# A change to a kernel

A Trainium2 kernel in raw Bass. Each change is traced through the code before it is run; then its result is given, and at the end why.

## The inputs

From the reference program:

~~~python
D_MODEL = 2048
BATCH = 1
SEQ = 256
DEPTH = 1
N_META = 16
SSM_WIDTH = D_MODEL // 2
SSM_GROUP = 16
SSM_GROUPS = SSM_WIDTH // SSM_GROUP
SSM_STATE = 64
DT_MIN = 1e-3
DT_MAX = 1e-1
HEAD_DIM = 128
N_HEADS = (D_MODEL // 2) // HEAD_DIM
N_KV_HEADS = 2
ATTN_WIDTH = N_HEADS * HEAD_DIM
KV_WIDTH = N_KV_HEADS * HEAD_DIM
WINDOW = 128
BLOCK = 128
N_BRANCH = 2
IN_COLS = SSM_WIDTH + ATTN_WIDTH + 2 * KV_WIDTH + N_BRANCH * D_MODEL
PEER_HEADS = 8
PEER_KEYS = 128
PEER_N_EXPERTS = PEER_KEYS * PEER_KEYS
PEER_QDIM = 256
PEER_TOPK = 16
PEER_TOKEN_BLOCK = 256
NORM_EPS = 1e-6
NEG_INF = -1e30
kernel_name = "hybrid_s5_swa_peer_encoder"
_drawn_inputs = setup_inputs
def setup_inputs(seed: int = 0) -> dict:
    key = jax.random.key(seed)
    ks = jax.random.split(key, 28)
    f32 = jnp.float32
    def nrm(k, shape, scale):
        return jax.random.normal(k, shape, f32) * scale
    G, P, C = SSM_GROUPS, SSM_STATE, SSM_GROUP
    n = jnp.arange(P, dtype=f32)
    return {
        "x": nrm(ks[0], (BATCH, SEQ, D_MODEL), 1.0),
        "meta_tokens": nrm(ks[1], (N_META, D_MODEL), 1.0),
        "norm_mix": 1.0 + nrm(ks[2], (DEPTH, D_MODEL), 0.05),
        "w_in": nrm(ks[3], (DEPTH, D_MODEL, IN_COLS), D_MODEL ** -0.5),
        "b_gate": nrm(ks[4], (DEPTH, N_BRANCH * D_MODEL), 0.02),
        "ssm_lam_re": -0.5 + nrm(ks[5], (DEPTH, 2, G, P), 0.01),
        "ssm_lam_im": math.pi * n + nrm(ks[6], (DEPTH, 2, G, P), 0.01),
        "ssm_log_dt": jax.random.uniform(ks[7], (DEPTH, 2, G), f32, math.log(DT_MIN), math.log(DT_MAX)),
        "ssm_b_re": nrm(ks[8], (DEPTH, 2, G, P, C), (2.0 * C) ** -0.5),
        "ssm_b_im": nrm(ks[9], (DEPTH, 2, G, P, C), (2.0 * C) ** -0.5),
        "ssm_c_re": nrm(ks[10], (DEPTH, 2, G, C, P), 0.5),
        "ssm_c_im": nrm(ks[11], (DEPTH, 2, G, C, P), 0.5),
        "ssm_d": nrm(ks[12], (DEPTH, SSM_WIDTH), 1.0),
        "ssm_w_glu": nrm(ks[13], (DEPTH, SSM_WIDTH, SSM_WIDTH), SSM_WIDTH ** -0.5),
        "ssm_b_glu": nrm(ks[14], (DEPTH, SSM_WIDTH), 0.02),
        "attn_sink": nrm(ks[15], (DEPTH, N_HEADS), 1.0),
        "w_proj_ssm": nrm(ks[16], (DEPTH, SSM_WIDTH, D_MODEL), SSM_WIDTH ** -0.5),
        "w_proj_attn": nrm(ks[17], (DEPTH, ATTN_WIDTH, D_MODEL), ATTN_WIDTH ** -0.5),
        "w_out": nrm(ks[18], (DEPTH, D_MODEL, D_MODEL), D_MODEL ** -0.5),
        "norm_ffn": 1.0 + nrm(ks[19], (DEPTH, D_MODEL), 0.05),
        "peer_w_q": nrm(ks[20], (DEPTH, D_MODEL, PEER_HEADS * PEER_QDIM), D_MODEL ** -0.5),
        "peer_k1": nrm(ks[21], (DEPTH, PEER_HEADS, PEER_KEYS, PEER_QDIM // 2), (PEER_QDIM // 2) ** -0.5),
        "peer_k2": nrm(ks[22], (DEPTH, PEER_HEADS, PEER_KEYS, PEER_QDIM // 2), (PEER_QDIM // 2) ** -0.5),
        "peer_u": nrm(ks[23], (DEPTH, PEER_N_EXPERTS, D_MODEL), D_MODEL ** -0.5),
        "peer_v": nrm(ks[24], (DEPTH, PEER_N_EXPERTS, D_MODEL), 0.5),
        "norm_final": 1.0 + nrm(ks[25], (D_MODEL,), 0.05),
    }
def setup_inputs(seed=0):
    import zlib
    import numpy as np
    out = dict(_drawn_inputs(seed))
    spreads = {}
    factors = {'b_gate': 5.237, 'ssm_lam_re': 6.799, 'ssm_b_glu': 5.101, 'attn_sink': 5.299}
    for name, (base, spread) in spreads.items():
        noise = np.random.default_rng([zlib.crc32(name.encode()), seed]).standard_normal(out[name].shape)
        drawn = base * np.exp(spread * noise) if base else spread * noise
        out[name] = __import__('jax').numpy.asarray(drawn.astype(out[name].dtype))
    for name, factor in factors.items():
        out[name] = (out[name] * factor).astype(out[name].dtype)
    return out
~~~

## The kernel

This version passes the check below. Parts that the changes do not touch are left out, as marked.

~~~python
from contextlib import ExitStack
import concourse.bass as bass
from concourse import mybir
import numpy as np
F32 = mybir.dt.float32
F32R = mybir.dt.float32r
U32 = mybir.dt.uint32
ALU = mybir.AluOpType
ACT = mybir.ActivationFunctionType
AX_X = mybir.AxisListType.X
P = 128
D = 2048
KT = D // P
META, SEQ = 16, 256
L = META + SEQ
TT = SEQ // P
SSM_W, GROUPS, GC, ST = 1024, 64, 16, 64
CT = SSM_W // P
NST = 2 * GROUPS * ST // P
SPC = NST // CT
HEADS, KVH, HD = 8, 2, 128
WINDOW = 128
GATES = 2 * D // P
PH, NK, TOPK = 8, 128, 16
EPS = 1e-6
RING = 4
# ... lines 27 to 30 left out
UV = 4
W_UK, W_V, W_Q, W_GATE, W_GLU, W_PROJ, W_OUT, W_PQ, W_END = 0, 10, 12, 20, 52, 56, 72, 88, 104
COLS, _at = {}, 0
# ... lines 34 to 36 left out
    COLS[_name] = (_at, _at + _n)
    _at += _n
NPAR = _at
# ... lines 40 to 42 left out
KEPT = SEQ // 2 + 1
WHOLE = 6
EARLY = 2
TO_ML = 1212
TURN = 3
# ... lines 48 to 53 stand in the diff
    with top:
        def sem(name):
            return top.enter_context(nc.semaphore(name))
        def sbt(stack, name, shape, dt=F32):
            return stack.enter_context(nc.sbuf_tensor(name, shape, dt))
        def over(*tensors):
            with ExitStack() as its:
                got = [sbt(its, name, shape, F32R) for name, shape in tensors]
            return got
        prm = sbt(top, "prm", [P, NPAR])
# ... lines 64 to 66 left out
        ring = sbt(top, "ring", [P, RING, D])
        hLx, = over(("hLx", [P, KT, SEQ]))
        xn = sbt(top, "xn", [P, TT, D])
        wh1, = over(("wh1", [P, 2, D]))
        ybH, yaH = over(("ybH", [P, HEADS, SEQ]), ("yaH", [P, CT, SEQ]))
        hs2 = sbt(top, "hs2", [P, TT, D])
        st = sbt(top, "st", [P, 16])
# ... lines 74 to 84 left out
        _, wh3 = over(("to_wh3", [P, 6 * D - (KT * L + 10 * L + KVH * HD + (HEADS + CT) * SEQ)]), ("wh3", [P, 2, D]))
# ... lines 86 to 143 left out
        exp_ = ExitStack()
        uv = sbt(exp_, "uv", [P, UV, 2, D])
        h2T = sbt(exp_, "h2T", [P, KT, SEQ])
        keyt = sbt(exp_, "keyt", [P, PH, 2, NK])
        gfin_q = sbt(exp_, "gfin_q", [P, 512])
        eid = sbt(exp_, "eid", [P, PAIRS, 2 * TOPK], U32)
        eidT = sbt(exp_, "eidT", [P, PAIRS, 2 * TOPK], U32)
        gw = sbt(exp_, "gw", [P, PAIRS, 2 * TOPK])
        sums = sbt(exp_, "sums", [P, 4, 32])
        av = sbt(exp_, "av", [P, 2, 2 * TOPK])
        ga = sbt(exp_, "ga", [P, 2, 2 * TOPK])
# ... lines 155 to 161 stand in the diff
        kr = sbt(exp_, "kr", [P, 2 * NK])
        tv = sbt(exp_, "tv", [P, 3, TOPK])
        ti = sbt(exp_, "ti", [P, 3, TOPK], U32)
        tif = sbt(exp_, "tif", [P, 4, TOPK])
        tq = sbt(exp_, "tq", [P, 2, TOPK], U32)
# ... lines 167 to 178 stand in the diff
        def col(name, a=0, b=None):
            lo, hi = COLS[name]
            return prm[:, lo + a:hi if b is None else lo + b]
# ... lines 182 to 187 stand in the diff
            return low_ring[:, n % RING, :].rearrange("p (m c) -> p m c", m=m, c=c)
        def high_slot(n):
            return (wh1 if n < W_GATE else wh2 if n < W_OUT or n % 4 < 2 else wh3)[:, n % 2, :]
# ... lines 191 to 199 left out
        s_x = [sem(f"s_x{t}") for t in range(TT + 1)]
        s_w = [sem(f"s_w{i}") for i in range(RING)]
        s_wdone = sem("s_wdone")
# ... lines 203 to 253 left out
        s_qp = sem("s_qp")
        s_ps, s_psc = sem("s_ps"), sem("s_psc")
        s_tk, s_gm, s_gex, s_eid = sem("s_tk"), sem("s_gm"), sem("s_gex"), sem("s_eid")
        s_u = [sem(f"s_u{i}") for i in range(UV)]
        s_vv = [sem(f"s_vv{i}") for i in range(UV)]
        s_dot = sem("s_dot")
        s_gl = sem("s_gl")
        s_eT, s_wp, s_wT, s_z, s_zero = sem("s_eT"), sem("s_wp"), sem("s_wT"), sem("s_z"), sem("s_zero")
        s_ex = sem("s_ex")
# ... lines 263 to 268 stand in the diff
        FIRST_MINUS = (((2, 0), (2, 1)), ((3, 0), (3, 1)), ((4, 0),), ((4, 1),), ((5, 0),), ((5, 1),), (), ((6, 0), (6, 1)))
        FIRST_OUT = ((0,), (1,), (2,), (), (3,), (), (4,), ())
        PPL = SPC
# ... lines 272 to 274 left out
        CHOSEN = [(0, 0)] + [c for g in range(PH // 2) for c in ((0, 2 * g + 1), (1, 2 * g), (1, 2 * g + 1), (0, 2 * g + 2)) if c[1] < PH]
        def chosen(T, h):
            return CHOSEN.index((T, h))
        def chosen_in(g):
# ... lines 279 to 284 stand in the diff
            return (b, t - k) if t >= k else (b - 1, t - k + PPL)
        def place(t):
            return t // PPC, t % 2, t % PPC // 2
        def units(t):
            cc, way, jp = place(t)
            return slice(4 * jp + way, 4 * jp + way + 3, 2)
        def after(b, t):
            return (b, 1) if t < PPC else (b + 1, 0)
        flat_ring = ring[:, :, :].rearrange("p r d -> p (r d)")
        def whole(T):
            at = (0, 2 * D - WHOLE * P, 4 * D - 2 * WHOLE * P, 4 * D - WHOLE * P)[T % RING]
# ... lines 296 to 306 left out
        def _(sp):
# ... lines 308 to 341 left out
            for n in range(W_OUT + 8, W_PQ):
# ... lines 343 to 347 left out
                if n == W_OUT + 10:
                    sp.dma_start(uv[:, 2, 1, :], W[W_PQ + 1, :, :]).then_inc(s_pq, 16)
                if n == W_OUT + 12:
                    sp.dma_start(gffn_b, gffn).then_inc(s_gbd, 16)
                if n == W_OUT + 13:
                    sp.dma_start(keyt[:, :, :, :].rearrange("p h s n -> p (h s n)"), keys).then_inc(s_key, 16)
                if n == W_OUT + 14:
                    for q in range(4):
                        sp.dma_start(gfin_q[32 * q:32 * q + 32, :], gfin[32 * q:32 * q + 32, 512 * q:512 * (q + 1)]).then_inc(s_gfd, 16)
            sp.wait_ge(s_front, 1)
            sp.dma_start(w_third, W[W_PQ + 2, :, :].rearrange("p (k c) -> p k c", c=P)).then_inc(s_third, 16)
            for s in range(RING):
                sp.wait_ge(s_wdone, W_PQ + s + 1)
                sp.dma_start(ring[:, s, :], W[W_PQ + 3 + s, :, :]).then_inc(s_w[s], 16)
            with sp.Fori(0, 2) as i:
                for s in range(RING):
                    sp.wait_ge(s_wdone, W_PQ + 8 + s + RING * i)
                    sp.dma_start(ring[:, s, :], W[bass.ds(W_PQ + 7 + s + RING * i, 1), :, :].rearrange("a p n -> (a p) n")
# ... lines 366 to 371 stand in the diff
                    sp.wait_ge(s_fin, 4 * t + 2 * half + 2)
                    for n in range(4):
                        at = slice(1024 * half, 1024 * (half + 1))
                        sp.dma_start(rows_out[t, n, :, 2 * half:2 * half + 2, :],
                                     xn[32 * n:32 * n + 32, t, at].rearrange("p (j i) -> p j i", j=2)).then_inc(s_out, 16)
            sp.wait_ge(s_out, 8 * 16 * TT)
        @block.gpsimd
        def _(pool):
            pool.sem_inc(s_msum, 2)
            pool.wait_ge(s_high, 1)
            pool.tensor_tensor(low_ring[:, 0, :], ring[:, 0, :], high_slot(0), ALU.subtract).then_inc(s_first, 1)
            pool.wait_ge(s_hL, 4 + KT)
            pool.wait_ge(s_xs, TT)
            pool.wait_ge(s_sq, 3)
            pool.tensor_tensor(hX, hH[:, KT - WHOLE:KT, META:L], hL[:, KT - WHOLE:KT, META:L], ALU.add).then_inc(s_hf, 1)
# ... lines 387 to 406 left out
            with pool.Fori(0, KT // 4) as i:
                for q in range(4):
                    pool.wait_ge(s_pm, 3 + q + 4 * i)
                    pool.tensor_tensor(fresh[:, q, :], gated[:, q % 2, 0, :], gated[:, q % 2, 1, :], ALU.add).then_inc(s_msum, 1)
                    pool.wait_ge(s_mh, 1 + q + 4 * i)
                    pool.tensor_tensor(flat(mL[:, bass.ds(q + 4 * i, 1), :]), fresh[:, q, :],
                                       flat(mH[:, bass.ds(q + 4 * i, 1), :]), ALU.subtract).then_inc(s_mT, 1)
            pool.wait_ge(s_wdone, RING + W_PQ)
            def input_rows_of(p, i):
                T, h, j = p // 4, 2 * (p % 4) + i // TOPK, i % TOPK
                m = PICKS * p + i
                if j == 0:
                    pool.wait_ge(s_eid, chosen(T, h) + 1)
                if p == 0 and i == 1:
                    pool.wait_ge(s_rows, TT)
                if p == 0 and i == 2:
# ... lines 423 to 436 stand in the diff
                        input_rows_of(p, i)
                    if p:
                        output_rows_of(p - 1, i)
                    if p == 0 and i == 8:
                        pool.wait_ge(s_wdone, RING + W_PQ + 3)
                        pool.memset(zd[:, :, :], 0.0).then_inc(s_zero, 1)
        @block.scalar
        def _(act):
# ... lines 445 to 451 left out
            act.sem_inc(s_qp, 2)
# ... lines 453 to 482 left out
            for m in range(W_V):
# ... lines 484 to 489 left out
                if m < CT:
                    for j in range(4):
                        for q in range(2):
                            at = 64 * (j % 2) + 32 * q
# ... lines 494 to 664 left out
            def square(T):
                act.wait_ge(s_hs, 4 + 7 + T)
                spare = sct[:, PH:2 * PH, :].rearrange("p h n -> p (h n)") if T else uv[:, 1, 1, :]
# ... lines 668 to 679 left out
            def peer_query(q, pair):
                act.wait_ge(s_wdone, RING + W_PQ + 1 + q + 4 * pair)
                nc.scalar.activation(qp[:, q % 2, :], ps[:, 4 + q % 2, 0:SEQ], ACT.Copy).then_inc(s_qp, 1)
            def peer_scores(hh, pair):
                act.wait_ge(s_ps, hh + 2 * pair + 1)
                act.wait_ge(s_nf, 2)
                for T in range(TT):
                    ins = nc.scalar.activation(flat(sct[:, bass.ds(T * PH + hh + 2 * pair, 1), :]),
                                               ps[:, 6 + hh, T * 2 * NK:(T + 1) * 2 * NK], ACT.Copy, scale=st[:, 2 + T:3 + T])
                ins.then_inc(s_psc, 1)
            def gate_exp(k):
                T, h = CHOSEN[k]
                act.wait_ge(s_gm, k + 1)
                nc.scalar.activation(gw[:, pair_of(T, h), TOPK * (h % 2):TOPK * (h % 2 + 1)], tv[:, 2, :], ACT.Exp, bias=gsum[:, 0:1],
                                     accum_out=gsum[:, 1:2]).then_inc(s_gex, 1)
            for q in range(2):
                act.wait_ge(s_fp, q + 1)
                nc.scalar.activation(qp[:, q, 0:P], ps[:, 2 + q, 0:P], ACT.Copy).then_inc(s_fq, 1)
            act.wait_ge(s_fp, 3)
            act.wait_ge(s_nf, 1)
            nc.scalar.activation(sct0[:, :], ps[:, 0, 0:2 * NK], ACT.Copy, scale=st[:, 2:3]).then_inc(s_fq, 1)
            gate_exp(0)
            square(1)
            last_rows_T(1)
            for q in range(2):
                act.wait_ge(s_wdone, RING + W_PQ + 1 + q)
                nc.scalar.activation(qp[:, q, P:SEQ], ps[:, 2 + q, P:SEQ], ACT.Copy).then_inc(s_qp, 1)
            root(1)
            act.wait_ge(s_ps, 1)
            act.wait_ge(s_nf, 2)
            nc.scalar.activation(sct[:, PH, :], ps[:, 6, 2 * NK:4 * NK], ACT.Copy, scale=st[:, 3:4]).then_inc(s_psc, 1)
# ... lines 711 to 758 stand in the diff
        def _(dve):
            dve.sem_inc(s_cpl, 16)
            dve.sem_inc(s_kbs, 2)
# ... lines 762 to 769 left out
            dve.sem_inc(s_dot, UV)
# ... lines 771 to 1149 left out
            def select(n, src=None):
# ... lines 1151 to 1153 left out
                def tl(ins):
                    k[0] += 1
                    ins.then_inc(s_tk, 1)
                    dve.wait_ge(s_tk, n * TK + k[0])
# ... lines 1158 to 1166 left out
                def cols_(ap):
                    return ap.rearrange("p (o a) -> p o a", o=1).broadcast_to([P, TOPK, TOPK])
                yield tl(nc.vector.tensor_tensor(cand[:, :, :], rows_(tv[:, 0, :]), cols_(tv[:, 1, :]), ALU.add))
                cf, of = cand[:, :, :].rearrange("p a b -> p (a b)"), oh[:, :, :].rearrange("p a b -> p (a b)")
                for ins in top16(tv[:, 2, :], ti[:, 2, :], cf, of):
                    yield tl(ins)
                nc.vector.tensor_scalar(gsum[:, 0:1], tv[:, 2, 0:1], -1.0, None, ALU.mult).then_inc(s_gm, 1)
                yield tl(nc.vector.tensor_scalar(tq[:, 0, :], ti[:, 2, :], 4, None, ALU.logical_shift_right))
                yield tl(nc.vector.tensor_scalar(tq[:, 1, :], ti[:, 2, :], TOPK - 1, None, ALU.bitwise_and))
                for s in range(2):
# ... lines 1177 to 1185 stand in the diff
                yield tl(nc.vector.tensor_scalar(gw[:, pair_of(T, h), at], gw[:, pair_of(T, h), at], gsum[:, 2:3], None, ALU.mult))
                assert k[0] == TK, k[0]
                if h % 2:
                    dve.wait_ge(s_eid, n + 1)
# ... lines 1190 to 1198 stand in the diff
                    dve.wait_ge(s_zero, 1)
                if p >= 2:
                    dve.wait_ge(s_ex, UV + PICKS * (p - 1))
                for b in range(4):
                    rows_ = slice(32 * b, 32 * b + 32)
                    ins = nc.vector.tensor_copy(zd[rows_, s, :].rearrange("p (s x) -> p s x", x=129)[:, :, 8 * b:8 * b + 97:32],
# ... lines 1205 to 1219 stand in the diff
                pass
            dve.wait_ge(s_wdone, RING + W_PQ)
            with_x(3, 1)
# ... lines 1223 to 1250 stand in the diff
            pe.sem_inc(s_wdone, RING)
            pe.sem_inc(s_bu, PPL)
            pe.sem_inc(s_y, PPL)
            pe.sem_inc(s_ex, UV)
            pe.sem_inc(s_gh, 2)
            pe.sem_inc(s_kb, 2)
            def weights_in(n0, i=0):
                pe.wait_ge(s_w[n0 % RING], 16 * (nth_load(n0) + 1) + 16 * i)
# ... lines 1259 to 1523 left out
            def last_out(c, k, T):
                n = W_OUT + 4 * c + k // 4
                wh, wl = whigh(n, 4, 512), wlow(n, 4, 512)
                dst, at = ps[:, 2 * ((c + 1) % 2) + T, :], slice(T * P, (T + 1) * P)
# ... lines 1528 to 1578 left out
            for half in range(2):
                pe.wait_ge(s_fq, half + 1)
                ins = nc.tensor.matmul(ps[:, 0, half * NK:(half + 1) * NK], qp[:, half, 0:P], keyt[:, 0, half, :],
                                       start=True, stop=True)
            ins.then_inc(s_fp, 1)
# ... lines 1584 to 1591 stand in the diff
            pe.wait_ge(s_fq, 3)
            residual(0, 0)
            pe.wait_ge(s_h2T, 4 + KT + 4)
            for q in range(2):
                head0(1, q, range(12, KT)).then_inc(s_wdone, 1)
            residual(0, 1)
            def peer_query(q, pair, part):
                third = (q, pair) == (2, 0)
                if part == 0:
                    if third:
                        pe.wait_ge(s_third, 16)
                    else:
                        weights_in(W_PQ + q - 3, pair)
                    pe.wait_ge(s_qp, 1 + q + 4 * pair)
                w = w_third if third else wtile(W_PQ + q - 3, KT, P)
                for k in range(8 * part, 8 * part + 8):
                    ins = nc.tensor.matmul(ps[:, 4 + q % 2, 0:SEQ], w[:, k, :], h2T[:, k, :], start=(k == 0), stop=(k == KT - 1))
                if part:
                    ins.then_inc(s_wdone, 1)
            def peer_scores(q, pair):
                hh, half = q // 2, q % 2
                pe.wait_ge(s_key, 16)
                pe.wait_ge(s_qp, 3 + q + 4 * pair)
                if half == 0:
                    pe.wait_ge(s_psc, 1 + hh + 2 * pair)
                for T in range(TT):
                    ins = nc.tensor.matmul(ps[:, 6 + hh, T * 2 * NK + half * NK:T * 2 * NK + (half + 1) * NK],
                                           qp[:, half, T * P:(T + 1) * P],
                                           keyt[:, bass.ds(2 * pair + hh, 1), half, :].rearrange("p a n -> p (a n)"),
                                           start=True, stop=True)
                if half:
                    ins.then_inc(s_ps, 1)
            for half in range(2):
                pe.wait_ge(s_qp, 3 + half)
                ins = nc.tensor.matmul(ps[:, 6, (2 + half) * NK:(3 + half) * NK], qp[:, half, P:SEQ], keyt[:, 0, half, :],
                                       start=True, stop=True)
            ins.then_inc(s_ps, 1)
            for n in range(2, 4):
                residual(0, n)
            for part in range(2):
                peer_query(2, 0, part)
            def picked(p, r):
# ... lines 1634 to 1668 stand in the diff
    f = lambda n: np.asarray(a[n], np.float32) if np.asarray(a[n]).dtype != np.float32 else np.asarray(a[n])
    w_in = f("w_in")[0]
    def tiles(w):
        k, n = w.shape
        return w.reshape(k // P, P, n // P, P).transpose(2, 1, 0, 3).reshape(n // P, P, k)
    def rows(w, c):
        k, n = w.shape
        m = D // c
        return w.reshape(k // P // m, m, P, n // c, c).transpose(3, 0, 2, 1, 4).reshape(-1, P, D)
# ... lines 1678 to 1692 left out
    alibi = np.concatenate([np.zeros((SEQ, META), np.float32), bias], 1).reshape(TT, P, L).transpose(1, 0, 2).reshape(P, TT * L)
# ... lines 1694 to 1698 left out
        np.broadcast_to(np.arange(L, dtype=np.float32), (P, L)), np.eye(P, dtype=np.float32), alibi,
        np.broadcast_to(np.arange(TOPK, dtype=np.float32), (P, TOPK)), column(f("norm_ffn")[0], KT)], axis=1)
# ... lines 1701 to 1725 left out
~~~

## The check

Each version is built for the chip and then run in the instruction-level simulator with its race detector on. The run must end, and the outputs must be finite and agree with the reference within bounds. A version can fail by a data race, a semaphore race, a deadlock, NaN or inf, wrong values, a read of memory that it has not written, or a refusal by the build. The simulator fills memory that was never written with NaN and refuses most reads of bytes that still belong to an earlier tile.

## Change 1, to the kernel above

~~~diff
--- before.py
+++ after.py
@@ -48,6 +48,9 @@
 PAIRS = TT * PH // 2
 PICKS = 2 * TOPK
 ZW = 8 * 129
+XT = 32
+E0 = NK - XT
+SEG = 8
 PART = (KT - WHOLE) // 2
 def build(nc, W, keys, par, bw, cw, meta, x, gffn, gfin, u_tab, v_tab, out):
     top = ExitStack()
@@ -155,7 +158,10 @@
         wp = sbt(exp_, "wp", [P, 2, 2 * TOPK])
         wT = sbt(exp_, "wT", [P, 2, 32])
         fin = sbt(exp_, "fin", [P, TT, 16])
-        sbt(exp_, "to_sct0", [P, 352])
+        e2f = sbt(exp_, "e2f", [P, TT, PH * TOPK])
+        kept = sbt(exp_, "kept", [P, 2 * TOPK], U32)
+        wm = sbt(exp_, "wm", [P, 2 * TOPK])
+        sbt(exp_, "to_sct0", [P, 32])
         sct0 = sbt(exp_, "sct0", [P, 2 * NK])
         qp = sbt(exp_, "qp", [P, 2, SEQ])
         ks = sbt(exp_, "ks", [P, 2 * NK])
@@ -167,12 +173,26 @@
         cand = sbt(exp_, "cand", [P, TOPK, TOPK])
         oh = sbt(exp_, "oh", [P, TOPK, TOPK])
         gsum = sbt(exp_, "gsum", [P, 4])
-        sbt(exp_, "to_over_mL", [P, 384])
-        over_mL = sbt(exp_, "over_mL", [P, KT, SEQ])
+        e1f = sbt(exp_, "e1f", [P, TT, PH * TOPK])
+        sbt(exp_, "to_late", [P, 128])
+        late = sbt(exp_, "late", [P, 2 * ZW + SEG * SEQ])
+        over_mL = late[:, 0:KT * SEQ].rearrange("p (k t) -> p k t", k=KT)
         w_third = over_mL[:, :, 0:P]
-        zd = over_mL[:, :, :].rearrange("p k t -> p (k t)")[:, 0:2 * ZW].rearrange("p (s z) -> p s z", s=2)
+        zd = late[:, 0:2 * ZW].rearrange("p (s z) -> p s z", s=2)
         sct = sbt(exp_, "sct", [P, TT * PH, 2 * NK])
         exp_.close()
+        acts = [late[:, 2 * ZW:2 * ZW + SEG * SEQ].rearrange("p (i t) -> p i t", i=SEG),
+                hs2[:, 0, :].rearrange("p (i t) -> p i t", i=SEG),
+                keyt[:, :, :, :].rearrange("p h s n -> p h (s n)"),
+                sct[:, 0:PH, :]]
+        def act_tile(i):
+            return acts[i // SEG][:, i % SEG, :]
+        h2flat = h2T[:, :, :].rearrange("p k t -> p (k t)")
+        oh2 = h2flat[:, 0:2 * 8 * NK].rearrange("p (s t n) -> p s t n", s=2, t=8)
+        half0 = h2flat[:, D:2 * D]
+        sct1 = sct[:, PH:2 * PH, :].rearrange("p h n -> p (h n)")
+        eTs = sct1[:, 0:TT * 3 * P].rearrange("p (t k n) -> p t k n", t=TT, k=3)
+        oh1 = sct1[:, TT * 3 * P:TT * 3 * P + 2 * 8 * XT].rearrange("p (s t n) -> p s t n", s=2, t=8)
         gffn_b = uv[:, 1, 0, :]
         w_head0 = uv[:, 2, :, :].rearrange("p q (m c) -> p q m c", c=P)
         ps = top.enter_context(nc.psum_tensor("ps", [P, 8, 512], F32))
@@ -182,6 +202,8 @@
         ident = col("ident")
         iota = col("iota")
         alibi = col("alibi").rearrange("p (b t) -> p b t", b=TT)
+        scales, roots_on = col("alibi", 0, SEQ), col("alibi", SEQ, 2 * SEQ).rearrange("p (t n) -> p t n", t=TT)
+        ones = prm[:, COLS["lam_re"][0]:COLS["lam_re"][0] + P]
         def wtile(n, m, c):
             return ring[:, n % RING, :].rearrange("p (m c) -> p m c", m=m, c=c)
         def wlow(n, m, c):
@@ -263,6 +285,8 @@
         s_sums, s_tot = sem("s_sums"), sem("s_tot")
         s_fsq, s_frt, s_fin, s_out = (sem(n) for n in ("s_fsq", "s_frt", "s_fin", "s_out"))
         s_fcp = sem("s_fcp")
+        s_dt, s_du, s_dm, s_da, s_ar, s_ag = (sem(n) for n in ("s_dt", "s_du", "s_dm", "s_da", "s_ar", "s_ag"))
+        s_oh, s_g, s_aw, s_dvd, s_qe = (sem(n) for n in ("s_oh", "s_g", "s_aw", "s_dvd", "s_qe"))
         LAG = 2
         PICKS_FROM = 4
         FIRST_HALVES = ((), ((2, 0), (2, 1)), ((3, 0),), ((3, 1),), ((4, 0),), ((4, 1),), ((5, 0),), ((5, 1),))
@@ -279,6 +303,23 @@
             return range(1 + 4 * g, min(5 + 4 * g, len(CHOSEN)))
         def pair_of(T, h):
             return T * (PH // 2) + h // 2
+        PQ_LOADS = (16, 15, 15, 15)
+        def dense_load(k):
+            return PQ_LOADS[k % 2] + k // 2 + 1 if k < XT else PQ_LOADS[k % RING] + (XT // 2 if k % RING < 2 else 0) + (k - XT) // RING + 1
+        ROUNDS = 4 * (XT + 1)
+        EARLY_ROUNDS = 8
+        PACK = PICKS + ROUNDS - EARLY_ROUNDS
+        def rounds_at(at):
+            return range(at - PICKS + EARLY_ROUNDS, min(at - PICKS + EARLY_ROUNDS + 1, ROUNDS)) if at >= PICKS else range(0)
+        def chunk_at(c):
+            return PACK + 1 + 4 * c // 3
+        def halves_by(at):
+            return max(0, min(64, 3 * (at - PACK - 1) // 2))
+        DENSE_V = PACK + 2 + 44
+        def quarter_at(n):
+            return DENSE_V + 16 * (n + 1)
+        def bank_at(b):
+            return PACK + 5 + 2 * (4 * b + 3) // 3
         block = top.enter_context(nc.Block())
         BODIES = CT // 2
         def behind(b, t, k):
@@ -366,6 +407,21 @@
                                  ).then_inc(s_w[s], 16)
             sp.wait_ge(s_wdone, W_PQ + 16)
             sp.dma_start(ring[:, 0, :], W[W_PQ + 15, :, :]).then_inc(s_w[0], 16)
+            for i in range(XT):
+                if i < 2:
+                    sp.wait_ge(s_wdone, RING + W_PQ + 16)
+                else:
+                    sp.wait_ge(s_dt, 4 * (i - 2) + 4)
+                sp.dma_start(ring[:, i % 2, :], u_tab[(E0 + i) * NK:(E0 + i + 1) * NK, :]).then_inc(s_w[i % 2], 16)
+            for k in range(XT):
+                n, m = k // SEG, k % SEG
+                if k < RING:
+                    sp.wait_ge(s_dm, 4 * XT)
+                else:
+                    sp.wait_ge(s_dvd, k - RING + 1)
+                rows4 = slice((E0 + 4 * m) * NK, (E0 + 4 * m + 4) * NK)
+                sp.dma_start(ring[:, k % RING, :].rearrange("p (i c) -> p i c", i=4),
+                             v_tab[rows4, 512 * n:512 * (n + 1)].rearrange("(i p) c -> p i c", p=P)).then_inc(s_w[k % RING], 16)
             rows_out = out.rearrange("(t c j) (n i) -> t n c j i", t=TT, j=4, n=4)
             for t in range(TT):
                 for half in range(2):
@@ -423,14 +479,17 @@
                     pool.wait_ge(s_wdone, RING + W_PQ + 2)
                 pool.wait_ge(s_dot, m + 1)
                 pool.indirect_dma_start(uv[:, m % UV, 0, :], None, u_tab,
-                                        bass.IndirectOffsetOnAxis(ap=eid[:, p, i:i + 1], axis=0)).then_inc(s_u[m % UV], 16)
+                                        bass.IndirectOffsetOnAxis(ap=eid[:, p, i:i + 1], axis=0),
+                                        bounds_check=E0 * NK - 1, oob_is_err=False).then_inc(s_u[m % UV], 16)
             def output_rows_of(p, r):
                 m = PICKS * p + r
                 if r == 0:
                     pool.wait_ge(s_eT, p + 1)
                 pool.wait_ge(s_ex, m + 1)
+                last = (E0 if m >= UV else NK) * NK - 1
                 pool.indirect_dma_start(uv[:, m % UV, 1, :], None, v_tab,
-                                        bass.IndirectOffsetOnAxis(ap=eidT[:, p, r:r + 1], axis=0)).then_inc(s_vv[m % UV], 16)
+                                        bass.IndirectOffsetOnAxis(ap=eidT[:, p, r:r + 1], axis=0),
+                                        bounds_check=last, oob_is_err=False).then_inc(s_vv[m % UV], 16)
             for p in range(PAIRS + 1):
                 for i in range(PICKS):
                     if p < PAIRS:
@@ -711,48 +770,103 @@
             def gelus(p, hh):
                 act.wait_ge(s_dot, UV + PICKS * p + TOPK * (hh + 1))
                 if p >= 2:
-                    act.wait_ge(s_wp, p - 1)
+                    act.wait_ge(s_wp, 4 * (p - 1))
                 at = slice(TOPK * hh, TOPK * (hh + 1))
                 nc.scalar.activation(ga[:, p % 2, at], av[:, p % 2, at], ACT.Gelu_apprx_tanh, scale=st[:, 2 + p // 4:3 + p // 4]
                                      ).then_inc(s_gl, 1)
+            def half_kept(at):
+                for j in range(4):
+                    if at:
+                        act.wait_ge(s_tot, j + 2)
+                    else:
+                        act.wait_ge(s_ex, UV + PICKS * 4)
+                    nc.scalar.activation(half0[:, 512 * j:512 * (j + 1)], ps[:, at + j, :], ACT.Copy).then_inc(s_fcp, 1)
             def squares_of(T):
-                if T == 0:
-                    act.wait_ge(s_ex, UV + PICKS * 4)
-                    for j in range(4):
-                        nc.scalar.activation(hs2[:, 0, 512 * j:512 * (j + 1)], ps[:, j, :], ACT.Copy).then_inc(s_fcp, 1)
-                else:
+                if T:
                     nc.scalar.activation(st[:, 14:15], st[:, 9:10], ACT.Sqrt)
-                spare = hs2 if T else xn
                 for j in range(4):
                     if T:
                         act.wait_ge(s_ex, UV + PICKS * PAIRS - 3 + j)
-                    nc.scalar.activation(spare[:, T, 512 * j:512 * (j + 1)], ps[:, 4 * T + j, :], ACT.Square,
-                                         accum_out=fin[:, T, j:j + 1]).then_inc(s_fsq, 1)
+                    nc.scalar.activation(hs2[:, 1, 512 * j:512 * (j + 1)] if T else xn[:, 0, 512 * j:512 * (j + 1)], ps[:, (0 if T else 4) + j, :],
+                                         ACT.Square, accum_out=fin[:, T, j:j + 1]).then_inc(s_fsq, 1)
+            def turned_rows(n):
+                i, c = n // 4, n % 4
+                if i < XT:
+                    act.wait_ge(s_dt, n + 1)
+                    if i >= 2:
+                        act.wait_ge(s_dm, 4 * (i - 2) + c + 1)
+                    nc.scalar.activation(ring[:, 2 + i % 2, 512 * c:512 * (c + 1)], ps[:, 4 + n % 2, :], ACT.Copy).then_inc(s_du, 1)
+                if i and c == 3:
+                    act.wait_ge(s_dm, 4 * i)
+                    if i - 1 >= 3 * SEG:
+                        act.wait_ge(s_tk, (chosen(0, PH - 1) + 1) * 31)
+                    nc.scalar.activation(act_tile(i - 1), ps[:, 6 + (i - 1) % 2, 0:SEQ], ACT.Copy).then_inc(s_da, 1)
+            def act_gelu(k):
+                act.wait_ge(s_ar, k + 1)
+                nc.scalar.activation(acts[k], acts[k], ACT.Gelu_apprx_tanh).then_inc(s_ag, 1)
             def roots_of(T):
                 act.wait_ge(s_frt, T + 1)
                 nc.scalar.activation(fin[:, T, 8:12], fin[:, T, 4:8], ACT.Sqrt).then_inc(s_fsq, 1)
             peer_query(2, 0)
             peer_query(3, 0)
             peer_scores(1, 0)
-            for p in range(PAIRS):
+            act.wait_ge(s_tot, 1)
+            nc.scalar.activation(scales, ps[:, 4, SEQ:2 * SEQ], ACT.Copy).then_inc(s_ag, 1)
+            peer_query(0, 1)
+            peer_query(1, 1)
+            gate_exp(1)
+            peer_query(2, 1)
+            peer_scores(0, 1)
+            peer_query(3, 1)
+            peer_query(0, 2)
+            peer_scores(1, 1)
+            gate_exp(2)
+            peer_query(1, 2)
+            gelus(0, 0)
+            peer_query(2, 2)
+            peer_scores(0, 2)
+            peer_query(3, 2)
+            gate_exp(3)
+            peer_query(0, 3)
+            peer_scores(1, 2)
+            peer_query(1, 3)
+            peer_query(2, 3)
+            peer_scores(0, 3)
+            gate_exp(4)
+            peer_query(3, 3)
+            peer_scores(1, 3)
+            for n in range(EARLY_ROUNDS):
+                turned_rows(n)
+            for p in range(1, PAIRS + 1):
                 exps = list(chosen_in(p)) if p < PH // 2 else []
                 for i in range(PICKS):
-                    if p and i == 1:
+                    at = PICKS * p + i
+                    if i == 0:
                         gelus(p - 1, 1)
+                        if p == PAIRS // 2 + 1:
+                            half_kept(0)
+                    for n in rounds_at(at):
+                        turned_rows(n)
+                        if n % (4 * SEG) == 8 and n > 4 * SEG:
+                            act_gelu(n // (4 * SEG) - 1)
                     if i % 8 == 5 and i // 8 < len(exps):
                         gate_exp(exps[i // 8])
-                    if i == TOPK + 1:
+                    if i == TOPK + 1 and p < PAIRS:
                         gelus(p, 0)
-                    if p < PH // 2 - 1:
-                        if i in (5, 9, 13, 17):
-                            peer_query((i - 5) // 4, p + 1)
-                        if i in (12, 20):
-                            peer_scores((i - 12) // 8, p + 1)
-                    if p == PAIRS // 2 + 1 and i == 3:
+                    if at == PACK:
+                        for T in range(TT):
+                            act.wait_ge(s_dt, 4 * XT + T + 1)
+                            nc.scalar.activation(eTs[:, T], ps[:, 4 + T, 0:3 * P].rearrange("p (k n) -> p k n", k=3), ACT.Copy).then_inc(s_du, 1)
+                        act_gelu(XT // SEG - 1)
+                    for n in range(4):
+                        if at == quarter_at(n):
+                            act.wait_ge(s_dvd, SEG * (n + 1))
+                            nc.scalar.activation(xn[:, 0, 512 * n:512 * (n + 1)], ps[:, 4 + 2 * (n % 2), :], ACT.Copy).then_inc(s_qe, 1)
+                    if at == quarter_at(3) + 3:
+                        half_kept(4)
                         squares_of(0)
-                    if p == PAIRS // 2 + 1 and i == 8:
+                    if p == PAIRS and i == PICKS - 4:
                         roots_of(0)
-            gelus(PAIRS - 1, 1)
             squares_of(1)
             roots_of(1)
         @block.vector
@@ -1177,9 +1291,10 @@
                     yield tl(nc.vector.tensor_copy(tif[:, 2 + s, :], tq[:, s, :]))
                     yield tl(nc.vector.tensor_tensor(oh[:, :, :], rows_(tif[:, 2 + s, :]), cols_(col("iota16")), ALU.is_equal))
                     yield tl(nc.vector.tensor_tensor(oh[:, :, :], oh[:, :, :], cols_(tif[:, s, :]), ALU.mult))
-                    yield tl(nc.vector.tensor_reduce(tif[:, 2 + s, :], oh[:, :, :], AX_X, ALU.add))
+                    yield tl(nc.vector.tensor_reduce((e1f, e2f)[s][:, T, TOPK * h:TOPK * (h + 1)], oh[:, :, :], AX_X, ALU.add))
                 at = slice(TOPK * (h % 2), TOPK * (h % 2 + 1))
-                nc.vector.scalar_tensor_tensor(eid[:, pair_of(T, h), at], tif[:, 2, :], float(NK), tif[:, 3, :], ALU.mult, ALU.add
+                nc.vector.scalar_tensor_tensor(eid[:, pair_of(T, h), at], e1f[:, T, TOPK * h:TOPK * (h + 1)], float(NK),
+                                               e2f[:, T, TOPK * h:TOPK * (h + 1)], ALU.mult, ALU.add
                                                ).then_inc(s_eid, 1)
                 dve.wait_ge(s_gex, n + 1)
                 yield tl(nc.vector.reciprocal(gsum[:, 2:3], gsum[:, 1:2]))
@@ -1190,9 +1305,13 @@
                     nc.vector.transpose(eidT[:, pair_of(T, h), :], eid[:, pair_of(T, h), :]).then_inc(s_eT, 1)
             def weights(p):
                 s = p % 2
+                nc.vector.tensor_scalar(kept[:, :], eid[:, p, :], float(E0 * NK), None, ALU.is_lt).then_inc(s_wp, 1)
+                nc.vector.memset(wp[:, s, :], 0.0).then_inc(s_wp, 1)
                 dve.wait_ge(s_gl, 2 * p + 2)
-                nc.vector.tensor_tensor(wp[:, s, :], ga[:, s, :], gw[:, p, :], ALU.mult).then_inc(s_wp, 1)
-                dve.wait_ge(s_wp, p + 1)
+                nc.vector.tensor_tensor(wm[:, :], ga[:, s, :], gw[:, p, :], ALU.mult).then_inc(s_wp, 1)
+                dve.wait_ge(s_wp, 4 * p + 3)
+                nc.vector.copy_predicated(wp[:, s, :], kept[:, :], wm[:, :]).then_inc(s_wp, 1)
+                dve.wait_ge(s_wp, 4 * p + 4)
                 nc.vector.transpose(wT[:, s, :], wp[:, s, :]).then_inc(s_wT, 1)
                 dve.wait_ge(s_wT, p + 1)
                 if p == 0:
@@ -1205,15 +1324,15 @@
                                                 wT[rows_, s, :].rearrange("p (s j) -> p s j", j=4))
                 ins.then_inc(s_z, 1)
             def final(T):
-                dve.wait_ge(s_tot, T + 1)
-                nc.vector.tensor_scalar(fin[:, T, 4:8], ps[:, 0, 0:4], 1.0 / D, EPS, ALU.mult, ALU.add).then_inc(s_frt, 1)
+                dve.wait_ge(s_tot, T + 6)
+                nc.vector.tensor_scalar(fin[:, T, 4:8], ps[:, 4 + T, 0:4], 1.0 / D, EPS, ALU.mult, ALU.add).then_inc(s_frt, 1)
                 dve.wait_ge(s_frt, T + 1)
                 dve.wait_ge(s_fsq, 5 * T + 5)
                 rstd(fin[:, T, 12:16], fin[:, T, 0:4], fin[:, T, 4:8], fin[:, T, 8:12])
                 dve.wait_ge(s_gfd, 64)
                 for j in range(4):
                     at = slice(512 * j, 512 * (j + 1))
-                    nc.vector.scalar_tensor_tensor(xn[:, T, at], ps[:, 4 + j, :] if T else hs2[:, 0, at], fin[:, T, 12 + j:13 + j], gfin_q[:, :],
+                    nc.vector.scalar_tensor_tensor(xn[:, T, at], ps[:, j, :] if T else half0[:, at], fin[:, T, 12 + j:13 + j], gfin_q[:, :],
                                                    ALU.mult, ALU.mult).then_inc(s_fin, 1)
             dve.wait_ge(s_fq, 3)
             for _ in select(0, sct0[:, :]):
@@ -1223,28 +1342,74 @@
             rows(1)
             mean_square(1)
             factor(1)
+            def act_scaled(k):
+                dve.wait_ge(s_ag, 1)
+                dve.wait_ge(s_da, SEG * (k + 1))
+                nc.vector.tensor_tensor(acts[k], acts[k], scales.rearrange("p (o t) -> p o t", o=1).broadcast_to([P, SEG, SEQ]), ALU.mult
+                                        ).then_inc(s_ar, 1)
+            def one_hots(c):
+                T, t0 = c // 16, 8 * (c % 16)
+                def over_keys(k, n):
+                    return eTs[:, T, k, t0:t0 + 8].rearrange("p (t o) -> p t o", o=1).broadcast_to([P, 8, n])
+                dve.wait_ge(s_du, 4 * XT + T + 1)
+                if c == 0:
+                    dve.wait_ge(s_dm, 4 * XT)
+                if c >= 2:
+                    dve.wait_ge(s_g, 2 * (c - 2) + 2)
+                nc.vector.tensor_tensor(oh1[:, c % 2], iota[:, E0:NK].rearrange("p (o n) -> p o n", o=1).broadcast_to([P, 8, XT]),
+                                        over_keys(0, XT), ALU.is_equal).then_inc(s_oh, 1)
+                nc.vector.tensor_tensor(oh2[:, c % 2], iota[:, 0:NK].rearrange("p (o n) -> p o n", o=1).broadcast_to([P, 8, NK]),
+                                        over_keys(1, NK), ALU.is_equal).then_inc(s_oh, 1)
+                dve.wait_ge(s_oh, 3 * c + 1)
+                nc.vector.tensor_tensor(oh1[:, c % 2], oh1[:, c % 2], over_keys(2, XT), ALU.mult).then_inc(s_oh, 1)
+            def act_weighted(b):
+                dve.wait_ge(s_g, 4 * (b + 1))
+                dve.wait_ge(s_ag, 1 + XT // SEG)
+                got = ps[:, 6 + b % 2, :].rearrange("p (t i) -> p i t", i=XT)
+                for k in range(XT // SEG):
+                    to = acts[k][:, :, 16 * b:16 * b + 16]
+                    ins = nc.vector.tensor_tensor(to, to, got[:, SEG * k:SEG * (k + 1), :], ALU.mult)
+                ins.then_inc(s_aw, 1)
             dve.wait_ge(s_rows, TT)
             for q in range(4):
                 nc.vector.tensor_copy(sums[32 * q:32 * q + 32, :, :], ident[32 * q:32 * q + 32, 32 * q:32 * q + 32].rearrange(
                     "p (o c) -> p o c", o=1).broadcast_to([32, 4, 32])).then_inc(s_sums, 1)
-            for p in range(PAIRS):
+            nc.vector.memset(ones, 1.0).then_inc(s_sums, 1)
+            for T in range(TT):
+                nc.vector.tensor_scalar(roots_on[:, T, :], ident, st[:, 2 + T:3 + T], None, ALU.mult).then_inc(s_sums, 1)
+            for p in range(PAIRS + 1):
                 T = p // 4
                 picks = (ins for n in (chosen_in(p) if T == 0 else ()) for ins in select(n))
                 for i in range(PICKS):
                     m = PICKS * p + i
-                    dve.wait_ge(s_u[m % UV], 16 * (m // UV + 1))
-                    nc.vector.tensor_tensor_reduce(uv[:, m % UV, 0, :], uv[:, m % UV, 0, :], xn[:, T, :], 1.0, 0.0,
-                                                   ALU.mult, ALU.add, av[:, p % 2, i:i + 1]).then_inc(s_dot, 1)
-                    if p and i == 1:
+                    if p < PAIRS:
+                        dve.wait_ge(s_u[m % UV], 16 * (m // UV + 1))
+                        nc.vector.tensor_tensor_reduce(uv[:, m % UV, 0, :], uv[:, m % UV, 0, :], xn[:, T, :], 1.0, 0.0,
+                                                       ALU.mult, ALU.add, av[:, p % 2, i:i + 1]).then_inc(s_dot, 1)
+                    if p and i == 0:
                         weights(p - 1)
                     if p or i >= PICKS_FROM:
                         for _ in range(4 if p else 5):
                             next(picks, None)
-                    if p == PAIRS // 2 + 1 and i == 8:
-                        final(0)
+                    for n in rounds_at(m):
+                        if n % (4 * SEG) == 6 and n > 4 * SEG:
+                            act_scaled(n // (4 * SEG) - 1)
+                    if m == PACK:
+                        act_scaled(XT // SEG - 1)
+                    for c in range(32):
+                        if chunk_at(c) == m:
+                            one_hots(c)
+                    for b in range(16):
+                        if bank_at(b) == m:
+                            act_weighted(b)
+                    for n in range(4):
+                        if quarter_at(n) + 1 == m:
+                            dve.wait_ge(s_dvd, SEG * (n + 1))
+                            at = slice(512 * n, 512 * (n + 1))
+                            nc.vector.tensor_tensor(hs2[:, 1, at], hs2[:, 1, at], ps[:, 5 + 2 * (n % 2), :], ALU.add).then_inc(s_qe, 1)
                 for _ in picks:
                     pass
-            weights(PAIRS - 1)
+            final(0)
             final(1)
         @block.tensor
         def _(pe):
@@ -1584,8 +1749,8 @@
             second(range(1, KT))
             def residual(T, j):
                 for n in range(4):
-                    nc.tensor.matmul(ps[32 * n:32 * n + 32, 4 * T + j, :], ident[:, j::4], hs2[:, T, n * 512:(n + 1) * 512],
-                                     start=True, stop=False, skip_group_check=True)
+                    nc.tensor.matmul(ps[32 * n:32 * n + 32, j, :], ident[:, j::4], hs2[:, T, n * 512:(n + 1) * 512],
+                                     start=(T == 0), stop=False, skip_group_check=True)
             for q in range(2):
                 head0(1, q, range(12))
             last_transposes(1)
@@ -1634,35 +1799,127 @@
                 m, T, j = PICKS * p + r, p // 4, r % 4
                 if r == 0:
                     pe.wait_ge(s_z, p + 1)
+                if p == 4 and r < 4:
+                    pe.wait_ge(s_fcp, r + 1)
                 pe.wait_ge(s_vv[m % UV], 16 * (m // UV + 1))
-                last = p % 4 == 3 and r >= PICKS - 4
                 for n in range(4):
-                    ins = nc.tensor.matmul(ps[32 * n:32 * n + 32, 4 * T + j, :], zd[:, p % 2, 32 * r:32 * r + 32],
-                                           uv[:, m % UV, 1, n * 512:(n + 1) * 512], start=False, stop=last, skip_group_check=True)
+                    ins = nc.tensor.matmul(ps[32 * n:32 * n + 32, j, :], zd[:, p % 2, 32 * r:32 * r + 32],
+                                           uv[:, m % UV, 1, n * 512:(n + 1) * 512], start=(p == 4 and r < 4),
+                                           stop=(p % 4 == 3 and r >= PICKS - 4), skip_group_check=True)
                 ins.then_inc(s_ex, 1)
             def totals(T):
                 pe.wait_ge(s_sums, 4)
                 pe.wait_ge(s_fsq, 5 * T + 4)
-                nc.tensor.matmul(ps[:, 0, 0:4], sums[:, :, :].rearrange("p n c -> p (n c)"), fin[:, T, 0:4], start=True, stop=True
+                nc.tensor.matmul(ps[:, 4 + T, 0:4], sums[:, :, :].rearrange("p n c -> p (n c)"), fin[:, T, 0:4], start=True, stop=True
                                  ).then_inc(s_tot, 1)
+            def dense_inputs():
+                for n in range(ROUNDS):
+                    i, c = n // 4, n % 4
+                    if i < XT:
+                        if c == 0:
+                            pe.wait_ge(s_w[i % 2], 16 * dense_load(i))
+                        if n >= 2:
+                            pe.wait_ge(s_du, n - 1)
+                        for k in range(4 * c, 4 * c + 4):
+                            ins = nc.tensor.transpose(ps[:, 4 + n % 2, k % 4 * P:(k % 4 + 1) * P], ring[:, i % 2, k * P:(k + 1) * P], ident)
+                        ins.then_inc(s_dt, 1)
+                    if i:
+                        pe.wait_ge(s_du, 4 * (i - 1) + c + 1)
+                        if c == 0 and i >= 3:
+                            pe.wait_ge(s_da, i - 2)
+                        for k in range(4 * c, 4 * c + 4):
+                            ins = nc.tensor.matmul(ps[:, 6 + (i - 1) % 2, 0:SEQ], ring[:, 2 + (i - 1) % 2, k * P:(k + 1) * P], h2T[:, k, :],
+                                                   start=(k == 0), stop=(k == KT - 1))
+                        ins.then_inc(s_dm, 1)
+                    yield
+            def picks_turned():
+                pe.wait_ge(s_tk, 31 * len(CHOSEN))
+                pe.wait_ge(s_du, 4 * XT)
+                for T in range(TT):
+                    for k, of in enumerate((e1f[:, T, :], e2f[:, T, :], gw[:, 4 * T:4 * T + 4, :].rearrange("p g k -> p (g k)"))):
+                        ins = nc.tensor.transpose(ps[:, 4 + T, k * P:(k + 1) * P], of, ident)
+                    ins.then_inc(s_dt, 1)
+            def gates_spread():
+                for h in range(64):
+                    b, c = h // 4, h // 2
+                    if h == 0:
+                        pe.wait_ge(s_da, XT)
+                    if h % 4 == 0 and b >= 2:
+                        pe.wait_ge(s_aw, b - 1)
+                    if h % 2 == 0:
+                        pe.wait_ge(s_oh, 3 * c + 3)
+                    for t in range(4 * (h % 2), 4 * (h % 2) + 4):
+                        at = XT * (8 * (c % 2) + t)
+                        ins = nc.tensor.matmul(ps[:, 6 + b % 2, at:at + XT], oh2[:, c % 2, t, :], oh1[:, c % 2, t, :], start=True, stop=True,
+                                               skip_group_check=True)
+                    ins.then_inc(s_g, 1)
+                    yield
+            def dense_outputs():
+                pe.wait_ge(s_aw, 16)
+                for n in range(4):
+                    if n == 0:
+                        pe.wait_ge(s_du, 4 * XT + 2)
+                    elif n >= 2:
+                        pe.wait_ge(s_qe, 2 * (n - 1))
+                    for m in range(SEG):
+                        k = SEG * n + m
+                        pe.wait_ge(s_w[k % RING], 16 * dense_load(XT + k))
+                        v4 = ring[:, k % RING, :].rearrange("p (i c) -> p i c", i=4)
+                        for i in range(4):
+                            for T in range(TT):
+                                ins = nc.tensor.matmul(ps[:, 4 + 2 * (n % 2) + T, :], act_tile(4 * m + i)[:, T * P:(T + 1) * P], v4[:, i, :],
+                                                       start=(m == 0 and i == 0), stop=(m == SEG - 1 and i == 3))
+                            if i == 1:
+                                yield
+                        ins.then_inc(s_dvd, 1)
+                        yield
+            def assembled():
+                for j in range(4):
+                    pe.wait_ge(s_qe, 8)
+                    for n in range(4):
+                        nc.tensor.matmul(ps[32 * n:32 * n + 32, 4 + j, :], ident[:, j::4], xn[:, 0, n * 512:(n + 1) * 512],
+                                         start=True, stop=False, skip_group_check=True)
+                    nc.tensor.matmul(ps[:, 4 + j, :], ident, half0[:, 512 * j:512 * (j + 1)], start=False, stop=True, skip_group_check=True
+                                     ).then_inc(s_tot, 1)
             peer_scores(2, 0)
             peer_query(3, 0, 0)
             peer_query(3, 0, 1)
+            pe.wait_ge(s_sums, 7)
+            pe.wait_ge(s_qp, 3 + 2)
+            nc.tensor.matmul(ps[:, 4, SEQ:2 * SEQ], ones, roots_on[:, :, :].rearrange("p t n -> p (t n)"), start=True, stop=True).then_inc(s_tot, 1)
             peer_scores(3, 0)
-            for p in range(PAIRS + 1):
-                if p == PAIRS // 2:
-                    pe.wait_ge(s_psc, 2 + PH)
-                    for j in range(4):
-                        residual(1, j)
+            for g in range(1, PH // 2):
+                for q in range(4):
+                    for part in range(2):
+                        peer_query(q, g, part)
+                    if q == 0 and g > 1:
+                        peer_scores(3, g - 1)
+                    if q:
+                        peer_scores(q - 1, g)
+            peer_scores(3, PH // 2 - 1)
+            pe.wait_ge(s_qp, 2 + 16)
+            pe.wait_ge(s_psc, 2 + PH)
+            inputs, spread, outputs = dense_inputs(), gates_spread(), dense_outputs()
+            for n in range(EARLY_ROUNDS):
+                next(inputs)
+            for p in range(1, PAIRS + 1):
                 for i in range(PICKS):
-                    if p:
-                        picked(p - 1, i)
-                    if p < PH // 2 - 1:
-                        if i % 2 and i < 16:
-                            peer_query(i // 4, p + 1, i // 2 % 2)
-                        if i in (6, 10, 14, 18):
-                            peer_scores((i - 6) // 4, p + 1)
-                    if p == PAIRS // 2 + 1 and i == 6:
+                    at = PICKS * p + i
+                    picked(p - 1, i)
+                    for n in rounds_at(at):
+                        next(inputs)
+                    if at == PACK:
+                        picks_turned()
+                    for _ in range(halves_by(at) - halves_by(at - 1)):
+                        next(spread)
+                    if at >= DENSE_V:
+                        next(outputs, None)
+                    if at == quarter_at(3) + 2:
+                        assembled()
+                    if at == quarter_at(3) + 5:
+                        for j in range(4):
+                            residual(1, j)
+                    if p == PAIRS and i == PICKS - 5:
                         totals(0)
             totals(1)
 def lay_out(a):
~~~

### Trace

**Step 1, the diff in order.**
- Constants: XT=32, E0=96, SEG=8.
- SBUF: new `e1f`, `e2f`, `kept`, `wm`. `late` replaces `over_mL`. `acts`, `oh1`, `oh2`, `eTs` and `half0` are views over dead tensors. `scales` and `roots_on` lie over alibi, `ones` over lam_re and lam_im.
- Semaphores: eleven new names. Schedule helpers are built on PACK = 32+132-8 = 156.
- SP: loads of u_tab and v_tab blocks into `ring`.
- Pool: gathers take `bounds_check`.
- ACT: `half_kept`, `turned_rows`, `act_gelu`, a `scales` copy from bank 4, queries flattened ahead of the loop.
- DVE: selected ids go to `e1f`/`e2f`. `weights` is masked, with four `s_wp` increments. New `act_scaled`, `one_hots`, `act_weighted`, quarter adds.
- PE: both token tiles accumulate in banks 0-3. Dense work uses banks 4-7. A `ones` matmul goes into bank 4, columns 256 to 511.

**Step 2, views.** `late` has 2·1032+2048 = 4112 columns, and `over_mL` takes 4096. `oh2` is 2·8·128 = 2048 columns, the first half of `h2T`; `half0` is the second half. `eTs` plus `oh1` is 768+512 = 1280 of 2048. alibi has 544 columns and 512 are used. The shapes fit.

**Step 3, skipped gather rows.** Is a stale slot harmful? An id of 12288 or more leaves its row of `uv` as it was. In the first four input gathers, slots 1 and 2 hold `gffn_b` and `w_head0`. Slot 3 is columns 6D to 8D of `uv`, and `to_wh3` is sized so that `wh3` starts at 6D there. Slot 0 lies over earlier tensors whose allocation is left out. A stale dot product in `av` goes through the gelu into `wm`, and `copy_predicated(wp, kept, wm)` over a zeroed `wp` drops it. For outputs, `last = (E0 if m >= UV else NK)*NK - 1` fills each slot fully first, so a zero weight meets finite data. Repeated in-place products with `xn` grow by a small factor per skip, which is far from overflow over plausible runs.

**Step 4, banks 0-3 for two tiles.** At p=4, r=0..3, `picked` waits `s_fcp >= r+1`, then writes bank r with start=True in each quadrant. `half_kept(0)` copies bank j after `s_ex >= 4+128`, when all tile 0 picks are in. `residual(1, j)` comes later with start=False and accumulates. This is in order.

**Step 5, `half0` over `h2T`.** It is first written at ACT step 160. `rounds_at(155)` gives n=131, where ACT waited `s_dm >= 128`, so every dense read of `h2T` is finished. `one_hots(0)` waits `s_dm >= 128` before `oh2`. Closed.

**Step 6, dense input ring.** PE round n≥2 waits `s_du >= n-1`, so bank 4+n%2 has been copied. ACT round i≥2 waits `s_dm >= 4(i-2)+c+1` before reusing ring slot 2+i%2. Bank 6+(i-1)%2 is reused after `s_da >= i-2`. At i=3 that means tile 0 is copied. The last trip, i=32, does only products. SP waits `s_dt >= 4(i-2)+4` per slot. This holds. The start of the `s_w` counts rests on `nth_load`, which is left out.

**Step 7, `s_qe` from two engines.** Could `s_qe >= 2` be met by ACT's quarters 0 and 1 while DVE still reads bank 5? Quarters are at 218, 234, 250, 266, with DVE's adds one step later. Before step 234 ACT runs `gelus(6,1)`, waiting `s_dot >= 228`, which includes dot 223. DVE issued that after the add at m=219. Before step 250, `gelus(7,0)` covers dot 239, after the add at 235. The counts mean what they should.

**Step 8, gate spreading.** `gates_spread` waits `s_aw >= b-1` before reusing a bank, and `one_hots(c)` waits `s_g >= 2(c-2)+2`. PE begins outputs at 202 and waits `s_aw >= 16`, whose last increment comes at DVE step 203. Dot 203 needs pool gather 203, which follows output gather 170, needing only pick 166. No cycle.

**Step 9, the `scales` matmul in bank 4.** PE runs `pe.wait_ge(s_qp, 3 + 2)`, then `nc.tensor.matmul(ps[:, 4, SEQ:2 * SEQ], ones, ...)` with `s_tot`+1. `s_qp` starts at 2, two head copies make 4, and `peer_query(2,0)` makes 5. So the earlier read of bank 4 is over before this write. `ones` and `roots_on` are covered by `s_sums >= 7` (4+1+2).

What holds the next PE write to bank 4 until ACT has read the result? PE goes on:
- `peer_scores(3, 0)`: waits `s_key` and `s_qp >= 6`. Half is 1, so no `s_psc` wait. It raises `s_ps` to 2.
- `peer_query(0, 1, 0)`: waits `weights_in(W_PQ - 3, 1)` and `s_qp >= 1+0+4 = 5`, already met. It writes `ps[:, 4, 0:SEQ]`.

ACT meanwhile runs `peer_query(3,0)` (`s_qp` = 6), then `peer_scores(1,0)`, which waits `s_ps >= 2`, makes two activations and increments `s_psc`. Only then does it run `act.wait_ge(s_tot, 1)` and the `scales` copy from `ps[:, 4, SEQ:2*SEQ]`.

So ACT's read of bank 4 starts after `peer_scores(3,0)`, and PE's sixteen matmuls into bank 4 start after that same instruction. The copy's own increment is `s_ag`, for which PE has no wait here. The only other gate is the weight load: tile W_PQ+4 goes to ring slot 1 after `s_wdone >= W_PQ+2`, long before.

**Step 10, does it count as a conflict?** The columns differ (0-255 and 256-511), so no byte is shared, and a start clears bits, not data. The Trainium skill's PSUM page says a TensorE write and a ScalarE read in one bank and quadrant at once collide even at disjoint columns, with the colliding read returning wrong data. Two score copies of 256 columns take around a microsecond. Sixteen matmuls of 256 columns in fp32 outlast that, so the read falls within the writes. Elsewhere in the printed change bank reuse waits for the reader: `residual(0,0)` on `s_fq`, `picked` on `s_fcp`, dense on `s_du`.

**Step 11, the tail.** `assembled` waits `s_qe >= 8`. `half_kept(4)` waits `s_tot >= j+2`, so each `half0` piece is rewritten after its matmul. `totals(0)` uses bank 4 after `s_fsq >= 4`, and `final(0)` waits `s_tot >= 6`. Counts 1, then 2 to 5, then 6 and 7 agree.

**Step 12, weighing.** The stale gather rows, shared `s_qe` and two-tile banks close. One fault stands: ACT's `scales` read of bank 4 is unordered against PE's `peer_query(0, 1)` writes to that bank, and the durations make overlap likely. The forecast is a PSUM bank conflict, reported as a race. The main doubt is whether the detector judges by bank or by bytes; by bytes, the version would probably pass.

Verdict before the run: it fails with a data race (chance of passing: 37 in 100).

### Result

The version failed with a data race.

~~~text
PsumBankConflict: PSUM bank conflict (core 0): Activation READ(ps) and the earlier PE WRITE(ps) both use PSUM bank 4, partitions 0-31, and nothing orders them: the earlier instruction is PE instruction #4467 and engine Activation is only synchronized with PE instructions through #4457.
Prior Instruction I-12975 :  PE Matmult out=[dt.float32@ps_set+2048:[[4096, 128], [1, 256]]] in=[dt.float32@h2T_set+2304:[[4096, 128], [1, 256]], dt.float32@ring_set+3200:[[8192, 128], [1, 128]]] start_tensor_calc=False stop_tensor_calc=False tile_size=(128, 128) tile_position=(0, 0) 
Current Instruction I-4410 : ACT Activation wait:S[s_tot]>=1 out=[dt.float32@prm_set+664:[[1240, 128], [1, 256]]] in=[dt.float32@ps_set+2304:[[4096, 128], [1, 256]], 0, 1, 0] func=ActivationFunctionType.Copy  update:S[s_ag]++1
~~~

## Trying a fix

Step 9 found this. The reader at `ps_set+2304` is the `scales` copy, synchronized through PE #4457. The writer, PE #4467, is the k = 9 product of `peer_query(0, 1, 1)`: `h2T_set+2304`, ring slot 1. A sibling slip: before `s_qe >= 4`, the DVE add at 251 is not ordered after ACT quarter 1.

~~~diff
--- before.py
+++ after.py
@@ -1405,4 +1405,6 @@
                     for n in range(4):
                         if quarter_at(n) + 1 == m:
+                            if n:
+                                dve.wait_ge(s_qe, 2 * n)
                             dve.wait_ge(s_dvd, SEG * (n + 1))
                             at = slice(512 * n, 512 * (n + 1))
@@ -1889,4 +1891,5 @@
             nc.tensor.matmul(ps[:, 4, SEQ:2 * SEQ], ones, roots_on[:, :, :].rearrange("p t n -> p (t n)"), start=True, stop=True).then_inc(s_tot, 1)
             peer_scores(3, 0)
+            pe.wait_ge(s_ag, 1)
             for g in range(1, PH // 2):
                 for q in range(4):
~~~

`s_ag >= 1` counts only the `scales` copy, and later gelus follow it on ACT. PE has by then issued what ACT needs, `s_ps = 2` and `s_tot = 1`, so no cycle forms. The DVE wait puts each add after the previous quarter's ACT copy, whose inputs come from earlier steps; the gelu waits on `s_dot` order the other direction. The remaining risk is a further fault in the long dense path or the left-out lines. Chance of passing: 76 in 100.

The patched version passed the check.

The run confirms that with `pe.wait_ge(s_ag, 1)` and the `s_qe` wait the check passes; the patched version was not run on a chip. The first line cures the reported fault. It gives up the overlap of pair 1's first query with ACT's score copies. The `s_qe` hunk was not tested alone, so it is not proven; separate semaphores for ACT and DVE would also mend that count.

## Why change 1 failed

The deciding rule, in the message and on the Trainium skill's PSUM page, is per bank and quadrant, so disjoint columns do not part two engines. Before the change, bank 4's query output was read by the copy that raises `s_qp`, which paces the next query; the added `scales` read is not counted in it. A chip would be harmed on overlap: that page records `PSUM_COLLISION` and wrong data in the colliding read (not run).

The trace in hindsight. Step 9 decided it, and step 10 applied the bank rule. The result settles step 12's doubt: the detector judges by bank.

Step 7 is false: "The counts mean what they should." It tested only ACT running ahead. `s_qe >= 4` can be met by ACT's quarter 0 and DVE's adds 0, 1 and 2 without ACT's quarter 1. DVE's last wait on ACT before step 251 is `s_gl >= 14`, from `gelus(6,1)` at ACT step 224, ahead of the copy at 234. PE could then overwrite bank 6 under that copy; no run reported it. The patched version removes it: `dve.wait_ge(s_qe, 2 * n)` holds add 2 until quarters 0 and 1 of both engines are counted. Step 12 repeats the error in "shared `s_qe`", and step 10's "Elsewhere in the printed change bank reuse waits for the reader" is false for the same bank 6.

Step 3 on slots 0 and 3 and step 6 on `nth_load` rested on left-out lines; step 10's durations were an estimate.

To carry over. When a change adds a result and its reader to spare columns of a PSUM bank in use, check that the next TensorE write to the same bank and quadrant is ordered after that reader, for example by its own increment or by that of a later compute instruction of its engine, since disjoint columns do not separate accesses.
